# A change to a kernel

A Trainium2 kernel in raw Bass. Each change is traced through the code before it is run; then its result is given, and at the end why.

## The inputs

From the reference program:

~~~python
D_MODEL = 1024
BATCH = 1
SEQ = 1024
DEPTH = 1
N_MIXERS = 2
N_META = 16
CHUNK = 64
FRONT_PAD = CHUNK - N_META
MLSTM_HEADS = 4
MLSTM_DQK = 128
MLSTM_DV = 256
GLA_HEADS = 4
GLA_DK = 128
GLA_DV = 256
GLA_GATE_RANK = 16
GLA_TAU = 16.0
N_GROUPS = 4
EXPERTS_PER_GROUP = 8
N_EXPERTS = N_GROUPS * EXPERTS_PER_GROUP
TOP_K = 2
D_EXPERT = 512
MOE_BLOCK = 128
DEEPNORM_ALPHA = (2.0 * DEPTH) ** 0.25
DEEPNORM_BETA = (8.0 * DEPTH) ** -0.25
LN_EPS = 1e-5
NEG = -1e30
kernel_name = "hybrid_mlstm_gla_hier_moe_deepnorm"
~~~

The reference program's inputs, by name, type and shape:

~~~text
x: float32 [1, 1024, 1024]
meta_tokens: float32 [16, 1024]
l0_w_in: float32 [1024, 3080]
l0_b_gates: float32 [8]
l0_head_norm_w: float32 [1024]
l0_w_out: float32 [1024, 1024]
l0_ln1_g: float32 [1024]
l0_ln1_b: float32 [1024]
l0_w_group: float32 [1024, 4]
l0_b_group: float32 [4]
l0_w_router: float32 [1024, 32]
l0_b_router: float32 [32]
l0_w_gate: float32 [32, 1024, 512]
l0_w_up: float32 [32, 1024, 512]
l0_w_down: float32 [32, 512, 1024]
l0_ln2_g: float32 [1024]
l0_ln2_b: float32 [1024]
l1_w_in: float32 [1024, 3088]
l1_w_gate_up: float32 [16, 512]
l1_b_gate: float32 [512]
l1_head_norm_w: float32 [1024]
l1_w_out: float32 [1024, 1024]
l1_ln1_g: float32 [1024]
l1_ln1_b: float32 [1024]
l1_w_group: float32 [1024, 4]
l1_b_group: float32 [4]
l1_w_router: float32 [1024, 32]
l1_b_router: float32 [32]
l1_w_gate: float32 [32, 1024, 512]
l1_w_up: float32 [32, 1024, 512]
l1_w_down: float32 [32, 512, 1024]
l1_ln2_g: float32 [1024]
l1_ln2_b: float32 [1024]
~~~

## The kernel

This version passes the check below. Parts that the changes do not touch are left out, as marked.

~~~python
import concourse.bass as bass
from concourse import mybir
F32 = mybir.dt.float32
F32R = mybir.dt.float32r
BF16 = mybir.dt.bfloat16
I32 = mybir.dt.int32
U32 = mybir.dt.uint32
ALU = mybir.AluOpType
ACT = mybir.ActivationFunctionType
AX = mybir.AxisListType.X
P = 128
D = 1024
KC = D // P
NMETA = 16
T = 1024
NT = T // P
NG = NT + 1
TA = T + NMETA
# ... lines 19 to 22 left out
ALPHA = 2.0 ** 0.25
EPS = 1e-5
# ... lines 25 to 27 left out
NE = 32
# ... lines 29 to 33 left out
ITEMS = NE + EXTRA
# ... lines 35 to 37 left out
K_TILES = ((0, 3), (3, 6), (6, 8))
# ... lines 39 to 45 left out
def wait(eng, sem, value):
    if isinstance(value, int) and value <= 0:
        return
    eng.wait_ge(sem, value)
def tile_cols(m):
    return slice(NMETA + m * P, NMETA + (m + 1) * P)
def halves(p):
    return slice(p * HALF, (p + 1) * HALF)
def build(nc, hcat, w_in, b_gates, head_norm_w, w_out, ln1_g, ln1_b, w_group, b_group, w_router,
# ... lines 55 to 57 left out
    o_rows = nc.dram_tensor("o_rows", (T, D), F32).ap()
    qk_rows = nc.dram_tensor("qk_rows", (NT, 2, P, H, P), F32).ap()
    h1_dram = nc.dram_tensor("h1_rows", (T, D), F32).ap()
    ys = nc.dram_tensor("expert_rows", (2 * T, D), F32).ap()
# ... lines 62 to 64 left out
    offsets = {}
    def at(name, shape, dt=F32):
        n = 1
        for s in shape[1:]:
            n *= s
        t = nc.alloc_sbuf_tensor_at(name, list(shape), dt, offset=cursor[0])
        offsets[name] = cursor[0]
        cursor[0] += (n * (2 if dt == BF16 else 4) + 31) // 32 * 32
        assert cursor[0] <= nc.sbuf_usable_end, (name, cursor[0])
        return t
    ident = at("ident", [P, P])
# ... lines 76 to 97 left out
    warg = at("warg", [P, NG, H])
    wprev = at("wprev", [P, NG, H])
    bl = at("bl", [H, NG])
    mcar = at("mcar", [H, NG + 1])
    mcl = at("mcl", [H, 2 * NG])
    kTm = at("kTm", [P, H, NMETA])
    bst = at("bst", [P, H, 6])
    bmv = at("bmv", [P, H, 2])
    ep = at("ep", [P, 8, H])
    lst = at("lst", [P, 2, 6])
    lmv = at("lmv", [P, 2, 4])
    lg = at("lg", [P, NT, NL])
    gbc = at("gbc", [P, KC, 2])
    cgb = at("cgb", [P, 2, NL])
    r_iota = at("r_iota", [P, P])
    r_val0 = at("r_val0", [P, 2])
    r_val1 = at("r_val1", [P, NT])
    r_thr = at("r_thr", [P, 8])
    tokrow = at("tokrow", [P, ITEMS], I32)
    dstrow = at("dstrow", [P, ITEMS], I32)
# ... lines 118 to 124 stand in the diff
    frs = at("frs", [P, NT])
    ftmp = at("ftmp", [P, NT])
    slots = cursor[0]
    whi = [at(f"whi{s}", [P, PIECE], F32R) for s in range(2)]
    wlo = [at(f"wlo{s}", [P, PIECE], F32R) for s in range(2)]
    x_at = cursor[0]
    xhi = at("xhi", [P, KC, TA], F32R)
    xlo = at("xlo", [P, KC, TA], F32R)
    work = cursor[0]
    raw = [None, None]
    raw[1] = at("raw1", [P, PIECE])
    raw[0] = at("raw0", [P, PIECE])
    xt_at = cursor[0]
    xt = [at(f"xt{i}", [P, D]) for i in range(2)]
    stage = [at(f"stage{i}", [P, 512]) for i in range(3)]
    gate_at = cursor[0]
    gT = at("gT", [4 * H, NG, P])
    at_ = at("aT", [H, NG, P])
    cm = at("cm", [H, NG, P])
    selpos = at("selpos", [H, H, P])
    cursor[0] = gate_at
    xtm = at("xtm", [NMETA, D])
    cursor[0] = xt_at
    cm_part = [at(f"cm_part{i}", [H, T], BF16) for i in range(3)]
    cursor[0] = offsets["gT"]
    wi = at("wi", [H, T])
    cursor[0] = offsets["aT"]
    wi_part = [at(f"wi_part{i}", [H, T], BF16) for i in range(2)]
    cursor[0] = xt_at + 3 * T * 2
    wi_part.append(at("wi_part2", [H, T], BF16))
    raw_out = [raw[1], nc.alloc_sbuf_tensor_at("raw_out1", [P, PIECE], F32, offset=offsets["wlo1"])]
    cursor[0] = offsets["raw0"]
# ... lines 157 to 163 left out
    assert cursor[0] <= offsets["stage0"]
    cursor[0] = offsets["stage0"]
    g1 = at("g1", [P, D])
    b1 = at("b1", [P, D])
    num = at("num", [P, H, DV + 1])
    osig = [at(f"osig{i}", [P, D]) for i in range(2)]
# ... lines 170 to 173 left out
    def over(t, name, shape, dt=F32):
        return nc.alloc_sbuf_tensor_at(name, list(shape), dt, offset=offsets[t])
    hres = [over(f"qkT{i}", f"hres{i}", [P, D]) for i in range(2)]
    z1 = [over(f"osig{i}", f"z1_{i}", [P, D]) for i in range(2)]
    h1t = [over(f"vext{i}", f"h1t{i}", [P, D]) for i in range(2)]
    h1T = over("cst", "h1T", [P, KC, P])
# ... lines 180 to 184 left out
    cursor[0] = offsets["raw0"]
    xg = [at(f"xg{i}", [P, D]) for i in range(2)]
# ... lines 187 to 192 left out
    yt = [at(f"yt{i}", [P, D]) for i in range(2)]
    tix = [at(f"tix{i}", [P, 1], I32) for i in range(2)]
    dix = [at(f"dix{i}", [P, 1], I32) for i in range(2)]
    cursor[0] = offsets["cm_rows"]
# ... lines 197 to 207 left out
    assert cursor[0] <= offsets["hnw"]
    r_rhsx = [over("r_oh", f"r_rhsx{i}", [P, 2, NT, 2, EXTRA], BF16)[:, i] for i in range(2)]
    cursor[0] = offsets["qsT"]
    r_ohr = [at(f"r_ohr{i}", [P, 2, P], BF16) for i in range(2)]
    r_rhs = [at(f"r_rhs{i}", [P, 2, 2, NE], BF16) for i in range(2)]
    r_junk = at("r_junk", [P, 2, NE])
    r_t1 = at("r_t1", [P, NE])
    r_big = at("r_big", [P, NE])
    r_g4 = at("r_g4", [P, NT, GROUPS])
    r_s = at("r_s", [P, 4, NT])
    cursor[0] = offsets["qsT"]
    r_ohrx = at("r_ohrx", [P, NT, 2, P], BF16)
    cursor[0] = offsets["qsT"]
    r_pr = at("r_pr", [P, NT, 2, NE], BF16)
    r_c8 = at("r_c8", [P, NT, 2, 8])
    assert cursor[0] <= offsets["r_kn"]
    cursor[0] = offsets["yt1"]
    r_cnt = at("r_cnt", [P, NE])
    r_ex8 = at("r_ex8", [P, NE, 8])
    r_e = at("r_e", [1, 3, ITEMS])
    r_cmp = at("r_cmp", [1, EXTRA, NE])
# ... lines 229 to 237 stand in the diff
    N_BANK = (4, 5)
    U_BANK = (6, 7)
    Z_BANK = (0, 1, 4, 5)
    LIST_COLS = slice(0, NE)
    RANK_COLS = slice(64, 64 + NE)
    COUNT_COLS = slice(128, 128 + NE)
    CC_COLS = slice(384, 384 + NL)
    S = {}
    def sem(name):
        if name not in S:
            S[name] = nc.alloc_semaphore(name)
        return S[name]
    first_landed = [sem(f"first_landed{s}") for s in range(4)]
    raw_landed = [sem(f"raw_landed{s}") for s in range(2)]
    out_landed = [sem(f"out_landed{s}") for s in range(2)]
    ex_landed = [[sem(f"ex_landed{k}_{p}") for p in range(2)] for k in range(3)]
    e_hi = [sem(f"e_hi{k}") for k in range(3)]
    e_lo = [sem(f"e_lo{k}") for k in range(3)]
    xt_landed = [sem(f"xt_landed{s}") for s in range(2)]
    stored = [sem(f"stored{s}") for s in range(3)]
    qk_landed = [sem(f"qk_landed{s}") for s in range(2)]
    o_landed = [sem(f"o_landed{s}") for s in range(2)]
    res_landed = [sem(f"res_landed{s}") for s in range(2)]
    h1_stored = [sem(f"h1_stored{s}") for s in range(2)]
    gathered = [sem(f"gathered{s}") for s in range(2)]
# ... lines 263 to 270 stand in the diff
        v_mm v_cp ones_ready kx_mm ks_done ksm_done e_mm ew_done s_mm sw_done b_row_mm qs_done n_mm num_done
        u_mm c_done rs_done nn_done gated_done ot_mm o_hi o_lo y_mm z_done h1_done ht_mm ht_cp lg_mm lg_done
# ... lines 273 to 279 stand in the diff
    down_w = w_down.rearrange("e (p k) n -> e p (k n)", k=FC)
    def piece_src(g):
        return w_in[:, COLS[g] * 512:(COLS[g] + 1) * 512].rearrange("(p k) n -> p k n", k=KC)
    def unit(u):
        if u < Q0:
            return ("o", u // NT, u % NT)
        if u < K0:
            return ("q", (u - Q0) // H, (u - Q0) % H)
        return ("k", (u - K0) // H, (u - K0) % H)
    block = nc.Block()
    block.__enter__()
    VU = [(0, 0), (NT, 0), (0, 1), (NT, 1)] + [(m, q) for m in range(1, NT) for q in range(2)]
    def lo_count(g):
        return 4 + 2 * g
    def units_stored(s, u):
        return 16 * len(range(s, u + 1, 3))
    @block.sync
    def _(sp):
        vec = lambda v, n: v.rearrange("(a n) -> a n", a=1).to_broadcast([n, v.shape[0]])
        def load_piece(g):
# ... lines 300 to 305 left out
        for part in range(4):
            c = slice(part * 1024, (part + 1) * 1024)
# ... lines 308 to 388 left out
        load_expert(0, 0, 2)
        sp.wait_ge(gathered[0], 16)
        load_expert(1, 1, 0)
        sp.wait_ge(N["routed_n"], 1)
        pairs_m1 = sp.value_load(npm1[0:1, 0:1], min_val=NE // 2 - 1, max_val=ITEMS // 2 - 1)
        def expert_of(j):
            return sp.value_load(eidx[0:1, bass.ds(j, 1)], min_val=0, max_val=NE - 1)
        with sp.Fori(0, pairs_m1) as i:
            for par in range(2):
                j = i * 2 + (1 + par)
                e = expert_of(j)
                load_expert(j, e, 1)
                load_expert(i * 2 + (2 + par), expert_of(i * 2 + (2 + par)), 0)
                load_expert(j, e, 2)
        j = pairs_m1 * 2 + 1
        e = expert_of(j)
        load_expert(j, e, 1)
        load_expert(j, e, 2)
        sp.wait_ge(N["g_mm"], pairs_m1 * 4 + 4)
        sp.dma_start(g2, vec(ln2_g, P)).then_inc(N["ln2_in"], 16)
# ... lines 409 to 424 stand in the diff
        g.memset(ident[:], 0.0)
        g.memset(upto[:], 1.0)
        g.memset(selpos[:], 0.0)
        g.memset(sel[:], 0.0)
        g.memset(onesb[:], 1.0)
        g.memset(identb[:], 0.0)
        g.memset(beforeb[:], 1.0)
        g.memset(maskb[:], 0.0)
        pool.drain()
        g.affine_select(out=ident[:], in_=ident[:], compare_op=ALU.not_equal, fill=1.0, base=0, pattern=[[-1, P]], channel_multiplier=1).then_inc(N["consts"], 1)
        g.affine_select(out=identb[:], in_=identb[:], compare_op=ALU.not_equal, fill=1.0, base=0, pattern=[[-1, P]], channel_multiplier=1)
        g.affine_select(out=upto[:], in_=upto[:], compare_op=ALU.is_ge, fill=0.0, base=0, pattern=[[1, P]], channel_multiplier=-1)
        g.affine_select(out=beforeb[:], in_=beforeb[:], compare_op=ALU.is_gt, fill=0.0, base=0, pattern=[[1, P]], channel_multiplier=-1)
        g.affine_select(out=maskb[:], in_=maskb[:], compare_op=ALU.is_ge, fill=NEG, base=0, pattern=[[1, P]], channel_multiplier=-1)
        g.affine_select(out=selpos[:], in_=selpos[:], compare_op=ALU.not_equal, fill=1.0, base=0, pattern=[[-1, H], [0, P]], channel_multiplier=1)
        for i in range(3):
            g.affine_select(out=sel[:], in_=sel[:], compare_op=ALU.not_equal, fill=1.0, base=-H * i, pattern=[[-1, H], [0, P]], channel_multiplier=1)
            pool.drain()
        g.memset(ones[:], 1.0).then_inc(N["consts"], 1)
        g.iota(r_iota[:].bitcast(I32), [[1, P]], base=0, channel_multiplier=0)
# ... lines 445 to 452 left out
        def store(u):
# ... lines 454 to 458 left out
            else:
                t0, t1 = ((0, 4), (4, 8))[a] if kind == "q" else K_TILES[a]
                dst = qk_rows[t0:t1, 0 if kind == "q" else 1, :, b, :].rearrange("n d t -> d n t")
                pool.dma_start(dst, stage[s][:, 0:(t1 - t0) * P].rearrange("d (n t) -> d n t", t=P)).then_inc(stored[s], 16)
# ... lines 463 to 472 left out
        last_token, last_row = pool.to_reg(T - 1), pool.to_reg(2 * T - 1)
        def gather(j, b):
# ... lines 475 to 485 left out
            g.indirect_dma_start(xg[b][:], None, h1_dram[0:T, :], bass.IndirectOffsetOnAxis(rows.bitcast(U32), 0),
                                 bounds_check=last_token, oob_is_err=False).then_inc(gathered[b], 16)
        def scatter(j, b):
            jj = slice(j, j + 1) if isinstance(j, int) else bass.ds(j, 1)
            wait(pool, scattered[b], (j - b) * 8)
            g.tensor_copy(dix[b][:], dstrow[:, jj]).then_inc(dix_ready[b], 2)
            wait(pool, N["y_cp"], j * 2 + 2)
            wait(pool, dix_ready[b], j - b + 2)
            pool.sem_inc(N["pool_passed"], 1)
            g.indirect_dma_start(ys[0:2 * T, :], bass.IndirectOffsetOnAxis(dix[b][:].bitcast(U32), 0), yt[b][:], None,
# ... lines 496 to 514 left out
    def _(act):
        a = nc.scalar
        def hi_count_part(g, part):
            act.wait_ge(raw_landed[g % 2], 16 * (g // 2 + g % 2))
            c = halves(part)
            a.activation(whi[g % 2][:, c], raw[g % 2][:, c], ACT.Copy).then_inc(N["hi_done"], 1)
# ... lines 521 to 523 left out
        def hi_first(part):
            act.wait_ge(first_landed[part], 16)
            c = slice(part * 1024, (part + 1) * 1024)
            a.activation(whi[0][:, c], raw[0][:, c], ACT.Copy).then_inc(N["hi_done"], 1)
        def wo_hi(q, ks_):
            act.wait_ge(out_landed[q], 16)
            act.wait_ge(N["v_mm"], len(VU) - 1 + q)
            for k in ks_:
                c = slice(k * 512, (k + 1) * 512)
                a.activation(whi[q][:, c], raw_out[q][:, c], ACT.Copy, scale=hnw[:, k:k + 1]).then_inc(N["wo_hi"], 1)
        def x_hi(n):
            for q in (2 * n, 2 * n + 1):
                half = q % 2
                act.wait_ge(N["xT_mm"], q + 1)
                a.activation(xhi[:, 4 * half:4 * half + 4, tile_cols(n)], ps[4 + q % 4][:].rearrange("p (k t) -> p k t", k=4), ACT.Copy).then_inc(N["x_hi"], 1)
        def x_hi_meta():
            act.wait_ge(N["xT_mm"], 2 * NT + 1)
            a.activation(xhi[:, :, 0:NMETA], ps[4][:, 0:KC * NMETA].rearrange("p (k t) -> p k t", k=KC), ACT.Copy).then_inc(N["x_hi"], 1)
        def evac(u):
# ... lines 543 to 548 left out
            elif kind == "q":
                a.activation(stage[s][:], ps[s][:], ACT.Copy, scale=QSCALE).then_inc(N["unit_cp"], 1)
            else:
                w = K_SPLIT[grp][1] - K_SPLIT[grp][0]
                m0 = NMETA if grp == 0 else 0
                if grp == 0:
                    a.activation(kTm[:, h, :], ps[s][:, 0:NMETA], ACT.Copy)
                a.activation(stage[s][:, 0:w - m0], ps[s][:, m0:w], ACT.Copy).then_inc(N["unit_cp"], 1)
# ... lines 557 to 561 left out
        a.activation(wg16[:, :, 0:2 * H], wg_raw[:], ACT.Copy).then_inc(N["wg_hi"], 1)
# ... lines 563 to 591 left out
        def v_evac(i):
            m, q = VU[i]
            act.wait_ge(N["v_mm"], i + 1)
            if m == NT:
                act.wait_ge(N["cm_in"], 48)
                act.wait_ge(N["wi_in"], 48)
                a.activation(vext[1][0:NMETA, 2 * q:2 * q + 2, 0:DV], ps[V_BANK[q]][0:NMETA, :].rearrange("p (h d) -> p h d", h=2), ACT.Copy).then_inc(N["v_cp"], 1)
            else:
                wait(act, N["u_mm"], 4 * m if m else 0)
                a.activation(vext[m % 2][:, 2 * q:2 * q + 2, 0:DV], ps[V_BANK[q]][:].rearrange("p (h d) -> p h d", h=2), ACT.Copy).then_inc(N["v_cp"], 1)
        def exps(c):
            act.wait_ge(N["e_mm"], c + 1)
            wait(act, N["n_mm"], 4 * c)
            for h in range(H):
                last = a.activation(ew[:, h, :], ps[F_BANK[0]][:, h * P:(h + 1) * P], ACT.Exp, bias=ga[:, 1 + c, h:h + 1])
            last.then_inc(N["ew_done"], 1)
        def normalise(c):
            act.wait_ge(N["rs_done"], c + 1)
            for h in range(H):
                last = a.activation(num[:, h, 0:DV], num[:, h, 0:DV], ACT.Identity, bias=ep[:, 7, h:h + 1], scale=ep[:, 5, h:h + 1])
            last.then_inc(N["nn_done"], 1)
        def gated_hi(c):
            for q in range(2):
                act.wait_ge(N["ot_mm"], 2 * c + q + 1)
                a.activation(xhi[:, 4 * q:4 * q + 4, tile_cols(c)], ps[U_BANK[q]][:].rearrange("p (k t) -> p k t", k=4), ACT.Copy).then_inc(N["o_hi"], 1)
        def copies(c):
            wait(act, N["gated_done"], c)
            for h in range(H):
                act.wait_ge(N["n_mm"], 4 * c + h + 1)
                a.activation(num[:, h, :], ps[N_BANK[h % 2]][:, 0:DV + 1], ACT.Copy).then_inc(N["num_done"], 1)
        def logit_constants():
            act.wait_ge(N["cc_mm"], 1)
            a.activation(ccs[:], ps[N_BANK[0]][0:2, CC_COLS], ACT.Copy).then_inc(N["cc_cp"], 1)
            for k in range(KC):
                last = a.activation(wgr[:, k, :], wgr[:, k, :], ACT.Copy, scale=gbc[:, k, 0:1])
# ... lines 627 to 654 left out
        def h1_store(i):
            act.wait_ge(N["h1_done"], i + 1)
            act.dma_start(h1_dram[i * P:(i + 1) * P, :], h1t[i % 2][:]).then_inc(h1_stored[i % 2], 16)
        def z_T(i):
            for q in range(2):
# ... lines 660 to 663 left out
                a.activation(h1T[:, 4 * q:4 * q + 4, :], ps[U_BANK[q]][:].rearrange("p (k t) -> p k t", k=4), ACT.Copy).then_inc(N["ht_cp"], 1)
        def hi_expert(j, k, p):
            wait(act, ex_landed[k][p], j * 16 + 16)
            if k == 0:
                wait(act, N["g_mm"], j * 2 + (p - 1))
# ... lines 669 to 672 left out
            a.activation(whi[k][:, halves(p)], raw_e[k][:, halves(p)], ACT.Copy).then_inc(e_hi[k], 1)
        def xg_hi(j, b):
            for q in range(2):
# ... lines 676 to 678 left out
                a.activation(xghi[b][:, 4 * q:4 * q + 4, :].rearrange("p k t -> p (k t)"), ps[q][:], ACT.Copy).then_inc(N["xg_hi"], 1)
        def silu(j):
            wait(act, N["g_mm"], j * 2 + 2)
            wait(act, N["gu_done"], j)
            a.activation(sg[:], ps[2][:], ACT.Silu).then_inc(N["silu_done"], 1)
        def hidden_hi(j):
            wait(act, N["guT_mm"], j + 1)
            wait(act, N["y2_mm"], j * 3)
            a.activation(ghi[:].rearrange("p k t -> p (k t)"), ps[4][:], ACT.Copy).then_inc(N["g_hi"], 1)
        def y_out(j, b, q):
            if q == 0:
                wait(act, scattered[b], (j - b) * 8)
            wait(act, N["y2_mm"], j * 3 + (1 + 2 * q))
            a.activation(yt[b][:, q * 512:(q + 1) * 512], ps[5 + q][:], ACT.Copy).then_inc(N["y_cp"], 1)
        for i in range(NT - 1):
            z_T(i)
            h1_store(i)
        act.wait_ge(N["y_mm"], 2 * NT - 1)
        for p in range(2):
            hi_expert(0, 0, p)
        z_T(NT - 1)
        h1_store(NT - 1)
        for k in (1, 2):
            for p in range(2):
                hi_expert(0, k, p)
        xg_hi(0, 0)
        hi_expert(1, 0, 0)
        xg_hi(1, 1)
        hi_expert(1, 0, 1)
        silu(0)
        act.wait_ge(N["routed_n"], 1)
# ... lines 710 to 726 stand in the diff
            if ahead == 2:
                hi_expert(j + 2, 0, 0)
            if ahead:
                silu(j + 1)
            if ahead == 2:
                hi_expert(j + 2, 0, 1)
# ... lines 733 to 739 stand in the diff
            if ahead:
                hi_expert(j + 1, 2, 1)
        item(0, 0)
        item(1, 1)
        with act.Fori(1, pairs_m1) as i:
            item(i * 2, 0)
# ... lines 746 to 757 stand in the diff
        tt, ts, stt = v.tensor_tensor, v.tensor_scalar, v.scalar_tensor_tensor
# ... lines 759 to 764 stand in the diff
                tt(tmp, y, y, ALU.mult)
                dve.drain()
                stt(tmp, tmp, -0.5, x, ALU.mult, ALU.mult)
                dve.drain()
                stt(y, tmp, 1.5, y, ALU.add, ALU.mult)
                dve.drain()
        def rsqrt_column(y, x, tmp):
            ts(x, x, EPS, None, ALU.add)
            dve.drain()
            ts(y.bitcast(I32), x.bitcast(I32), -0.5, float(0x5F3759DF), ALU.mult, ALU.add)
            ts(x, x, -0.5, None, ALU.mult)
            dve.drain()
            for _ in range(3):
                stt(tmp, y, y, x, ALU.mult, ALU.mult)
                dve.drain()
                stt(y, tmp, 1.5, y, ALU.add, ALU.mult)
                dve.drain()
        def lo(g):
            for part in range(2):
                dve.wait_ge(N["hi_done"], lo_count(g - 1) + part + 1)
                c = halves(part)
                tt(wlo[g % 2][:, c], raw[g % 2][:, c], whi[g % 2][:, c].bitcast(F32), ALU.subtract).then_inc(N["lo_done"], 1)
        def lo_first(part):
            dve.wait_ge(N["hi_done"], part + 1)
            c = slice(part * 1024, (part + 1) * 1024)
            tt(wlo[0][:, c], raw[0][:, c], whi[0][:, c].bitcast(F32), ALU.subtract).then_inc(N["lo_done"], 1)
        def wo_lo(q, ks_):
            for k in ks_:
                dve.wait_ge(N["wo_hi"], KC * q + k + 1)
                c = slice(k * 512, (k + 1) * 512)
                stt(wlo[q][:, c], raw_out[q][:, c], hnw[:, k:k + 1], whi[q][:, c].bitcast(F32), ALU.mult, ALU.subtract).then_inc(N["wo_lo"], 1)
        def x_lo(n):
            for q in (2 * n, 2 * n + 1):
                half = q % 2
                dve.wait_ge(N["x_hi"], q + 1)
                cols = (slice(None), slice(4 * half, 4 * half + 4), tile_cols(n))
                tt(xlo[cols], ps[4 + q % 4][:].rearrange("p (k t) -> p k t", k=4), xhi[cols].bitcast(F32), ALU.subtract).then_inc(N["x_lo"], 1)
# ... lines 802 to 823 left out
        tt(gts[:], rows16[:, :, 0:2 * H], bg[:].unsqueeze(1).to_broadcast([P, NG, 2 * H]), ALU.add)
        dve.drain()
        tt(gts[:], gts[:], rows16[:, :, 2 * H:], ALU.add)
        dve.drain()
        stt(glf[:], gts[:, :, H:2 * H], -1.0, gts[:, :, H:2 * H], ALU.mult, ALU.max).then_inc(N["g_cols"], 1)
        lo(2)
        dve.wait_ge(N["g_logs"], 1)
        ts(gtmp[:], gtmp[:], 1.0, None, ALU.add).then_inc(N["g_cols"], 1)
        dve.wait_ge(N["g_logs"], 2)
        stt(glf[:], gts[:, :, H:2 * H], 0.0, gtmp[:], ALU.min, ALU.subtract).then_inc(N["g_cols"], 1)
# ... lines 834 to 845 left out
        for n in range(NG):
# ... lines 847 to 849 left out
            tt(mcar[:, n + 1:n + 2], bl[:, n:n + 1], cm[:, n, w - 1:w], ALU.add)
# ... lines 851 to 856 left out
        ts(cm_part[0][:], cm_flat, -1.0, None, ALU.mult)
        dve.drain()
        stt(at_[:, 0:NT, :].rearrange("p n t -> p (n t)"), cm_flat, -1.0, cm_part[0][:], ALU.mult, ALU.subtract)
# ... lines 860 to 871 left out
        stt(garg[:, 0, 1:, :], gb[:, 1:, :], -1.0, gcm[:], ALU.mult, ALU.subtract)
# ... lines 873 to 902 left out
        def head_norm(c):
# ... lines 904 to 907 left out
            stt(ep[:, 0, :], den, -1.0, den, ALU.mult, ALU.max)
# ... lines 909 to 920 left out
            rsqrt(ep[:, 6, :], ep[:, 4, :], ep[:, 3, :])
            tt(ep[:, 5, :], ep[:, 6, :], ep[:, 2, :], ALU.mult)
            dve.drain()
            stt(ep[:, 7, :], mean, -1.0, ep[:, 5, :], ALU.mult, ALU.mult).then_inc(N["rs_done"], 1)
# ... lines 925 to 929 left out
        def gated_lo(c):
            for q in range(2):
                dve.wait_ge(N["o_hi"], 2 * c + q + 1)
                cols = (slice(None), slice(4 * q, 4 * q + 4), tile_cols(c))
                tt(xlo[cols], ps[U_BANK[q]][:].rearrange("p (k t) -> p k t", k=4), xhi[cols].bitcast(F32), ALU.subtract).then_inc(N["o_lo"], 1)
        def state(c):
            for h in range(H):
                dve.wait_ge(N["u_mm"], 4 * c + 5 + h)
                stt(cst[:, h, :], cst[:, h, :], wprev[:, 1 + c, h:h + 1], ps[U_BANK[h % 2]][:, 0:DV + 1], ALU.mult, ALU.add).then_inc(N["c_done"], 1)
                if c == NT - 2:
                    wo_lo(0, range(4 + h, 5 + h))
        def residual(i, q):
            s = slice(q * 512, (q + 1) * 512)
# ... lines 943 to 947 left out
            stt(z1[i % 2][:, s], hres[i % 2][:, s], ALPHA, ps[Z_BANK[(2 * i + q) % 4]][:], ALU.mult, ALU.add).then_inc(N["z_done"], 1)
        def norm_sums(i):
# ... lines 950 to 960 left out
            stt(h1t[b][:], z[:], lmv[:, b, 0:1], g1[:], ALU.subtract, ALU.mult)
        def norm_rows(i):
            b = i % 2
            rsqrt_column(lmv[:, b, 2:3], lmv[:, b, 1:2], lmv[:, b, 3:4])
            stt(h1t[b][:], h1t[b][:], lmv[:, b, 2:3], b1[:], ALU.mult, ALU.add).then_inc(N["h1_done"], 1)
# ... lines 966 to 968 left out
        def logit_terms():
# ... lines 970 to 974 left out
            ts(cgb[:, 0, :], cgb[:, 0, :], -1.0, None, ALU.mult)
            tt(cgb[:, 1, :], cgb[:, 1, :], bgr[:], ALU.add)
# ... lines 977 to 979 left out
        def top_two(i):
            b, row = i % 2, lg[:, i, :]
            dve.wait_ge(N["lg_mm"], i + 1)
            stt(row, cgb[:, 0, :], lmv[:, b, 0:1], ps[F_BANK[0]][:, 0:NL], ALU.mult, ALU.add).then_inc(N["lg_done"], 1)
            dve.drain()
            stt(row, row, lmv[:, b, 2:3], cgb[:, 1, :], ALU.mult, ALU.add)
# ... lines 986 to 992 left out
            stt(r_in[:].rearrange("p (g e) -> p g e", g=GROUPS), r_pen[:].unsqueeze(2).to_broadcast([P, GROUPS, PER_GROUP]), NEG,
                row[:, GPAD:].rearrange("p (g e) -> p g e", g=GROUPS), ALU.mult, ALU.add)
# ... lines 995 to 1001 left out
            tt(r_a[:, i, :], r_oh[:, i, 0, :], r_oh[:, i, 1, :], ALU.add).then_inc(N["r_hot"], 1)
            wait(dve, N["list_mm"], i - 1)
            tt(r_rhs[b][:, 0], r_oh[:, i], r_val0[:].unsqueeze(2).to_broadcast([P, 2, NE]), ALU.mult)
            ts(r_rhs[b][:, 1], r_oh[:, i], float(2 * P * i), None, ALU.mult)
            dve.drain()
            tt(r_acum[:, i + 1, :], r_acum[:, i, :], r_a[:, i, :], ALU.add)
        def slots(i):
            dve.wait_ge(N["rk_mm"], i + 1)
            dve.drain()
            for k in range(2):
                stt(r_junk[:, k, :], r_oh[:, i, k, :], 1.0, ps[F_BANK[0]][:, RANK_COLS], ALU.mult, ALU.mult, accum_out=r_rank[:, i, k:k + 1])
# ... lines 1013 to 1016 left out
        def token_rows(bank, cols, at_col):
            n = cols.stop - cols.start
            stt(r_t1[:, 0:n], ps[bank][:, cols], 0.5, r_big[:, 0:n], ALU.is_lt, ALU.mult)
            dve.drain()
            stt(dstrow[:, at_col:at_col + n], ps[bank][:, cols], -1.0, r_t1[:, 0:n], ALU.add, ALU.add)
            dve.drain()
            return ts(tokrow[:, at_col:at_col + n], dstrow[:, at_col:at_col + n], 1, None, ALU.arith_shift_right)
        def item_count():
# ... lines 1025 to 1029 left out
            red(r_ex[:, 0, :], r_ex8[:], ALU.add)
            dve.drain()
            v.tensor_tensor_scan(r_ex[:, 1, :], r_ex[:, 0, :], r_ex[:, 0, :], 0.0, ALU.add, ALU.max)
# ... lines 1033 to 1036 left out
            ts(r_e[:, 2, 0:1], r_ex[0:1, 1, NE - 1:NE], float(NE - 1), None, ALU.add)
            dve.drain()
            red(r_e[:, 1, 0:EXTRA], r_cmp[:], ALU.add)
            v.tensor_copy(npm1[:, 1:2], r_e[:, 2, 0:1])
            dve.drain()
            ts(r_e[:, 0, NE:], r_e[:, 1, 0:EXTRA], float(NE - 1), None, ALU.min)
            ts(npm1[:, 0:1], npm1[:, 1:2], 1, None, ALU.arith_shift_right)
            dve.drain()
            v.tensor_copy(eidx[:], r_e[:, 0, :])
            ts(npm1[:, 2:3], npm1[:, 0:1], -1.0, None, ALU.add).then_inc(N["routed_n"], 1)
        def past_128():
# ... lines 1048 to 1052 left out
            red(flat(r_kn[:, 0]), r_c8[:].rearrange("p n k j -> p (n k) j"), ALU.add)
            red(flat(r_kn[:, 1]), r_pr[:].rearrange("p n k e -> p (n k) e"), ALU.add)
        def past_128_items():
# ... lines 1056 to 1058 left out
            stt(slot, over_c, -float(P), rank, ALU.mult, ALU.add)
            tt(base, base, over_c, ALU.add)
            dve.drain()
            stt(item_x, over_c, 1.0, base, ALU.min, ALU.mult)
            dve.drain()
            tt(r_eq[:].rearrange("p n k j -> p (n k) j"), r_iota[:, 1:EXTRA + 1].unsqueeze(1).to_broadcast([P, 2 * NT, EXTRA]),
               item_x.unsqueeze(2).to_broadcast([P, 2 * NT, EXTRA]), ALU.is_equal)
            dve.drain()
            tt(r_rhsx[0], r_eq[:], r_val0[:].unsqueeze(1).unsqueeze(3).to_broadcast([P, NT, 2, EXTRA]), ALU.mult)
            tt(r_rhsx[1], r_eq[:], r_val1[:].unsqueeze(2).unsqueeze(3).to_broadcast([P, NT, 2, EXTRA]), ALU.mult)
        def past_128_slots():
            slot = r_kn[:, 2].rearrange("p n k -> p (n k)")
            tt(r_ohrx[:].rearrange("p n k s -> p (n k) s"), r_iota[:].unsqueeze(1).to_broadcast([P, 2 * NT, P]), slot.unsqueeze(2).to_broadcast([P, 2 * NT, P]), ALU.is_equal).then_inc(N["rx_done"], 1)
        def rows_past_128():
            dve.wait_ge(N["rx_mm"], 1)
            v.memset(r_big[:], 1e6)
            dve.drain()
            token_rows(U_BANK[1], slice(0, EXTRA), NE).then_inc(N["routed_x"], 1)
        def expert_weights():
            tt(r_g4[:], lg[:, :, 0:GROUPS], r_gv[:, :, 0:1].to_broadcast([P, NT, GROUPS]), ALU.subtract)
            tt(r_s[:, 0, :], r_tv[:, :, 1], r_tv[:, :, 0], ALU.subtract).then_inc(N["w_arg"], 1)
            dve.wait_ge(N["w_exp"], 1)
            red(r_s[:, 2, :], r_g4[:], ALU.add)
            ts(r_s[:, 3, :], r_s[:, 1, :], 1.0, None, ALU.add)
            dve.drain()
            tt(r_s[:, 2, :], r_s[:, 2, :], r_s[:, 3, :], ALU.mult)
            dve.drain()
# ... lines 1086 to 1091 stand in the diff
            weigh(c)
            if c < NT - 1:
                scale_k(c)
            if c == NT - 1:
                wo_lo(1, range(4))
            scale_q(c)
            if c:
                gate_rows(c - 1)
            if c == NT - 1:
                wo_lo(1, range(4, 8))
            if c:
                gated_lo(c - 1)
            if c == NT - 2:
                wo_lo(0, range(4))
            if c < NT - 1:
                state(c)
        head_norm(NT - 1)
        residual(0, 0)
        residual(0, 1)
        gate_rows(NT - 1)
        norm_sums(0)
# ... lines 1113 to 1147 left out
        def xg_lo(j, b):
            for q in range(2):
                wait(dve, N["xg_hi"], j * 2 + (q + 1))
                s = slice(4 * q, 4 * q + 4)
# ... lines 1152 to 1155 left out
            tt(gu[:], sg[:], ps[3][:], ALU.mult).then_inc(N["gu_done"], 1)
        def hidden_lo(j):
            wait(dve, N["g_hi"], j + 1)
            tt(glo[:].rearrange("p k t -> p (k t)"), ps[4][:], ghi[:].rearrange("p k t -> p (k t)").bitcast(F32), ALU.subtract).then_inc(N["g_lo"], 1)
        for k in range(2):
            for p in range(2):
                lo_expert(0, k, p)
        xg_lo(0, 0)
        for p in range(2):
            lo_expert(0, 2, p)
        item_count()
        lo_expert(1, 0, 0)
        xg_lo(1, 1)
        lo_expert(1, 0, 1)
        dve.wait_ge(N["routed_n"], 1)
        pairs_m1 = dve.value_load(npm1[0:1, 0:1], min_val=NE // 2 - 1, max_val=ITEMS // 2 - 1)
        def item(j, b, ahead=2):
            times_up(j)
            if ahead:
                lo_expert(j + 1, 1, 0)
# ... lines 1176 to 1181 stand in the diff
                lo_expert(j + 1, 1, 1)
            if ahead == 2:
                lo_expert(j + 2, 0, 0)
                lo_expert(j + 2, 0, 1)
                xg_lo(j + 2, b)
            if ahead:
                lo_expert(j + 1, 2, 0)
                lo_expert(j + 1, 2, 1)
            if isinstance(j, int) and j < 3:
                (past_128, past_128_items, past_128_slots)[j]()
        for j in range(4):
            item(j, j % 2)
        with dve.Fori(2, pairs_m1) as i:
            item(i * 2, 0)
# ... lines 1196 to 1222 stand in the diff
        def mm3(out, lh, ll, rh, rl, first, last):
            t.matmul(out, lh, rh, start=first, stop=False)
            t.matmul(out, lh, rl, start=False, stop=False)
            return t.matmul(out, ll, rh, start=False, stop=last)
        def chunked(w):
            return w[:].rearrange("p (k n) -> p k n", k=KC)
        def x_T(n):
            pe.wait_ge(xt_landed[n % 2], 16 * (n // 2 + 1))
            xv = xt[n % 2][:].rearrange("p (m k) -> p k m", k=KC)
            for half in range(2):
                q = 2 * n + half
                wait(pe, N["x_lo"], q - 3)
                for k in range(4):
                    last = t.transpose(ps[4 + q % 4][:, k * P:(k + 1) * P], xv[:, 4 * half + k, :], ident[:])
                last.then_inc(N["xT_mm"], 1)
        def x_T_meta():
            pe.wait_ge(N["xm_landed"], 16)
            xv = xtm[:].rearrange("p (m k) -> p k m", k=KC)
            pe.wait_ge(N["x_lo"], 2 * NT - 3)
            for k in range(KC):
                last = t.transpose(ps[4][:, k * NMETA:(k + 1) * NMETA], xv[:, k, :], ident[0:NMETA, 0:NMETA])
# ... lines 1244 to 1253 left out
        def qk_unit(u):
# ... lines 1255 to 1258 left out
            wh, wl, hc = chunked(whi[slot]), chunked(wlo[slot]), slice(h * DQ, (h + 1) * DQ)
# ... lines 1260 to 1273 left out
        def gate_tokens():
            pe.wait_ge(N["grow_cp"], 1)
            for n in range(NG):
                last = t.transpose(ps[6][:, n * 4 * H:(n + 1) * 4 * H], gT[:, n, :], ident[0:4 * H, 0:4 * H])
# ... lines 1278 to 1281 left out
        def a_by_head():
            pe.wait_ge(N["g_cols"], 4)
            for n in range(NT):
                t.transpose(ps[4 + n // 4][0:H, (n % 4) * P:(n % 4 + 1) * P], ga[:, n + 1, :], ident[:])
            t.transpose(ps[3][0:H, 0:NMETA], ga[0:NMETA, 0, :], ident[0:NMETA, 0:NMETA])
# ... lines 1287 to 1290 left out
        def maxima():
            pe.wait_ge(N["m_rows"], 1)
            for n in range(NT):
                t.transpose(ps[6][:, n * H:(n + 1) * H], cm[:, n + 1, :], ident[0:H, 0:H])
# ... lines 1295 to 1332 left out
        def values(i, ks_=range(KC)):
            m, q = VU[i]
            c = slice(0, NMETA) if m == NT else tile_cols(m)
# ... lines 1336 to 1363 left out
        def keys(c):
            pe.wait_ge(N["ew_done"], c + 1)
            for h in range(H):
                last = t.transpose(ps[F_BANK[0]][:, h * DQ:(h + 1) * DQ], qkT[c % 2][:, 1, h, :], ident[:])
# ... lines 1368 to 1375 left out
        def meta_state():
            pe.wait_ge(N["gate_exp"], 1)
            pe.wait_ge(N["unit_cp"], UNITS)
            for h in range(H):
                last = t.transpose(ps[F_BANK[0]][0:NMETA, h * DQ:(h + 1) * DQ], kTm[:, h, :], ident[:])
# ... lines 1381 to 1387 left out
        def attend(c):
            pe.wait_ge(N["qs_done"], c + 1)
            pe.wait_ge(N["v_cp"], VU.index((c, 1)) + 1)
# ... lines 1391 to 1403 left out
        def gated_T(c):
# ... lines 1405 to 1407 left out
            for q in range(2):
                wait(pe, N["o_lo"], 2 * c + q - 1)
                for k in range(4):
                    last = t.transpose(ps[U_BANK[q]][:, k * P:(k + 1) * P], gv[:, 4 * q + k, :], ident[:])
# ... lines 1412 to 1428 left out
        def z_T(i):
# ... lines 1430 to 1433 left out
            for q in range(2):
                for k in range(4):
                    last = t.transpose(ps[U_BANK[q]][:, k * P:(k + 1) * P], zv[:, 4 * q + k, :], ident[:])
# ... lines 1437 to 1531 left out
        def rows_T(j, b):
# ... lines 1533 to 1535 left out
            for q in range(2):
                for k in range(4):
                    last = t.transpose(ps[q][:, k * P:(k + 1) * P], xv[:, 4 * q + k, :], ident[:])
                last.then_inc(N["xgT_mm"], 1)
        def up_or_gate(j, b, k, bank, done, chunks=range(KC)):
            wh = whi[k][:].rearrange("p (k n) -> p k n", k=KC)
            wl = wlo[k][:].rearrange("p (k n) -> p k n", k=KC)
            for kk in chunks:
# ... lines 1544 to 1546 left out
                if kk % 4 == 3:
                    last.then_inc(done, 1)
        def gate_begin(j, b):
            wait(pe, N["xg_lo"], j * 2 + 2)
            wait(pe, N["silu_done"], j)
            up_or_gate(j, b, 0, 2, N["g_mm"], range(0, 3))
        def gate_end(j, b):
            up_or_gate(j, b, 0, 2, N["g_mm"], range(3, KC))
# ... lines 1555 to 1557 left out
        def hidden_T(j):
# ... lines 1559 to 1561 left out
            for k in range(FC):
                last = t.transpose(ps[4][:, k * P:(k + 1) * P], gv[:, k, :], ident[:])
            last.then_inc(N["guT_mm"], 1)
        def down(j):
            wait(pe, N["g_lo"], j + 1)
            wait(pe, N["y_cp"], j * 2)
            wh = whi[2][:].rearrange("p (k n) -> p k n", k=FC)
            wl = wlo[2][:].rearrange("p (k n) -> p k n", k=FC)
            for q in range(2):
                c = slice(q * 512, (q + 1) * 512)
# ... lines 1572 to 1580 left out
                gate_begin(j + 1, 1 - b)
            hidden_T(j)
            if isinstance(j, int) and j == 3:
                list_past_128()
            if ahead:
                gate_end(j + 1, 1 - b)
            if ahead == 2:
                rows_T(j + 2, b)
            down(j)
        pe.wait_ge(N["routed"], 1)
        pe.wait_ge(N["lg_done"], NT)
        rows_T(0, 0)
        gate_begin(0, 0)
        gate_end(0, 0)
        rows_T(1, 1)
        pe.wait_ge(N["routed_n"], 1)
        pairs_m1 = pe.value_load(npm1[0:1, 0:1], min_val=NE // 2 - 1, max_val=ITEMS // 2 - 1)
        for j in range(4):
            item(j, j % 2)
        with pe.Fori(2, pairs_m1) as i:
            item(i * 2, 0)
# ... lines 1602 to 1607 stand in the diff
        "b_router", "w_gate", "w_up", "w_down", "ln2_g", "ln2_b"]
def kernel(x, meta_tokens, **params):
    import numpy as np
    import concourse.bacc as bacc
    from concourse.bass_utils import run_bass_kernel_spmd
    nc = bacc.Bacc("TRN2", target_bir_lowering=False, num_devices=1)
    x = np.asarray(x)
    rows = np.concatenate([np.asarray(meta_tokens), x[0]])
    arrays = {"hcat": rows}
    args = [nc.dram_tensor("hcat", rows.shape, F32, kind="ExternalInput").ap()]
    for name in _INS:
        arrays["l0_" + name] = np.ascontiguousarray(params["l0_" + name])
        args.append(nc.dram_tensor("l0_" + name, arrays["l0_" + name].shape, F32, kind="ExternalInput").ap())
    out = nc.dram_tensor("out", (T, D), F32, kind="ExternalOutput").ap()
    build(nc, *args, out)
    r = run_bass_kernel_spmd(nc, [arrays], core_ids=[0])
    return r.results[0]["out"].reshape(1, T, D)
~~~

## The check

Each version is built for the chip and then run in the instruction-level simulator with its race detector on. The run must end, and the outputs must be finite and agree with the reference within bounds. A version can fail by a data race, a semaphore race, a deadlock, NaN or inf, wrong values, a read of memory that it has not written, or a refusal by the build. The simulator fills memory that was never written with NaN and refuses most reads of bytes that still belong to an earlier tile.

## Change 1, to the kernel above

~~~diff
--- before.py
+++ after.py
@@ -118,7 +118,7 @@
     eidx = at("eidx", [1, ITEMS], I32)
     npm1 = at("npm1", [1, 4], I32)
     wts = at("wts", [P, NT, 2])
-    fsum = at("fsum", [P, NT])
+    fsum = at("fsum", [P, NT, 2])
     fneg = at("fneg", [P, NT])
     fsq = at("fsq", [P, NT])
     fvar = at("fvar", [P, NT])
@@ -229,9 +229,11 @@
     assert cursor[0] <= offsets["tix0"]
     hh = [over(("raw1", "whi0")[n // 4], f"hh{n}", [P, 4, D])[:, n % 4, :] for n in range(NT)]
     yy = [over(("raw_up", "raw_down", "whi1", "wlo1")[n // 2], f"yy{n}", [P, 2, 2, D])[:, n % 2] for n in range(NT)]
-    ln2_gb = over("wlo0", "ln2_gb", [P, 4, D])
+    ln2_gb = over("wlo0", "ln2_gb", [P, 2, D])
     g2, b2 = ln2_gb[:, 0, :], ln2_gb[:, 1, :]
-    PAIR = 2
+    diags = nc.alloc_sbuf_tensor_at("diags", [P, 11, P], F32, offset=offsets["wlo0"] + 2 * D * 4)
+    BY_PE = (1, 3, 4, 6, 7)
+    SUM_BANK = {1: (0, 1), 3: (2, 3), 4: (4, 7), 6: (5, 6), 7: (0, 1)}
     ps = [nc.alloc_psum_tensor(f"bank{i}", [P, 512], F32) for i in range(8)]
     V_BANK = (0, 1)
     F_BANK = (2, 3)
@@ -263,8 +265,7 @@
     tix_ready = [sem(f"tix_ready{s}") for s in range(2)]
     dix_ready = [sem(f"dix_ready{s}") for s in range(2)]
     scattered = [sem(f"scattered{s}") for s in range(2)]
-    y_landed = [sem(f"y_landed{n}") for n in range(NT)]
-    h_landed = [sem(f"h_landed{n}") for n in range(NT)]
+    rows_landed = [sem(f"rows_landed{n}") for n in range(NT)]
     names = """wg_in small_in xm_landed ln1_in consts xT_mm x_hi x_lo wg_hi wg_lo wo_hi wo_lo grow_mm grow_cp
         gtok_mm g_cols g_logs b_mm aT_mm m_rows mb_mm g_arg gate_exp
         wi_arg wi_exp cm_split wi_split cm_in wi_in hi_done lo_done unit_mm unit_cp
@@ -273,7 +274,7 @@
         cc_mm cc_cp cc_out cc_in wg_scaled r_hot rk_mm r_slot list_mm cnt_mm routed routed_n
         rx_done rx_mm routed_x w_arg w_exp pool_passed
         xgT_mm xg_hi xg_lo g_mm silu_done u2_mm gu_done guT_mm g_hi g_lo y2_mm y_cp
-        ln2_in f_scaled f_sum f_sq f_out out_stored""".split()
+        ln2_in f_scaled diag_in second_landed f_mm f_sum f_mean f_sq f_out out_stored""".split()
     N = {n: sem(n) for n in names}
     gate_w = w_gate.rearrange("e (p k) n -> e p (k n)", k=KC)
     up_w = w_up.rearrange("e (p k) n -> e p (k n)", k=KC)
@@ -409,16 +410,24 @@
         sp.dma_start(b2, vec(ln2_b, P)).then_inc(N["ln2_in"], 16)
         for n in range(NT):
             t0 = n * P
-            sp.dma_start(hh[n], h1_dram[t0:t0 + P, :]).then_inc(h_landed[n], 16)
+            sp.dma_start(hh[n], h1_dram[t0:t0 + P, :]).then_inc(rows_landed[n], 16)
         for s in range(2):
             sp.wait_ge(scattered[s], pairs_m1 * 16 + 16)
         for n in range(NT):
+            sp.wait_ge(rows_landed[n], 16)
+        for k in range(2):
+            sp.dma_start(yy[0][:, k, :], ys[0:2 * P, :].rearrange("(p a) d -> a p d", a=2)[k]).then_inc((rows_landed[0], N["second_landed"])[k], 16)
+        for n in range(1, NT):
             t0 = n * P
-            sp.dma_start(yy[n].rearrange("p a d -> p (a d)"), ys[2 * t0:2 * (t0 + P), :].rearrange("(p a) d -> p (a d)", a=2)).then_inc(y_landed[n], 16)
-        for n in range(NT):
+            sp.dma_start(yy[n].rearrange("p a d -> p (a d)"), ys[2 * t0:2 * (t0 + P), :].rearrange("(p a) d -> p (a d)", a=2)).then_inc(rows_landed[n], 16)
+        for n in range(NT - 1):
             sp.wait_ge(N["f_out"], n + 1)
             sp.dma_start(out[n * P:(n + 1) * P, :], yy[n][:, 0, :]).then_inc(N["out_stored"], 16)
-        sp.wait_ge(N["out_stored"], 16 * NT)
+        for q in range(2):
+            sp.wait_ge(N["f_out"], NT + q)
+            c = slice(q * 512, (q + 1) * 512)
+            sp.dma_start(out[T - P:T, c], yy[NT - 1][:, 0, c]).then_inc(N["out_stored"], 16)
+        sp.wait_ge(N["out_stored"], 16 * (NT + 1))
     @block.gpsimd
     def _(pool):
         g = nc.gpsimd
@@ -710,17 +719,16 @@
         pairs_m1 = act.value_load(npm1[0:1, 0:1], min_val=NE // 2 - 1, max_val=ITEMS // 2 - 1)
         def scale_rows(tiles):
             for n in tiles:
-                act.wait_ge(h_landed[n], 16)
+                act.wait_ge(rows_landed[n], 16)
                 a.activation(hh[n], hh[n], ACT.Copy, scale=ALPHA).then_inc(N["f_scaled"], 1)
         def item(j, b, ahead=2):
             if ahead:
                 hi_expert(j + 1, 1, 0)
                 hi_expert(j + 1, 1, 1)
             if not ahead:
-                scale_rows(range(0, 4))
+                scale_rows((0, 2))
             hidden_hi(j)
             if not ahead:
-                scale_rows(range(4, 6))
                 act.wait_ge(N["w_arg"], 1)
                 a.activation(r_g4[:], r_g4[:], ACT.Exp)
                 a.activation(r_s[:, 1, :], r_s[:, 0, :], ACT.Exp).then_inc(N["w_exp"], 1)
@@ -733,7 +741,7 @@
                 xg_hi(j + 2, b)
             y_out(j, b, 0)
             if not ahead:
-                scale_rows(range(6, 8))
+                scale_rows((5,))
             if ahead:
                 hi_expert(j + 1, 2, 0)
             y_out(j, b, 1)
@@ -746,12 +754,26 @@
             item(i * 2 + 1, 1)
         item(pairs_m1 * 2, 0, ahead=1)
         item(pairs_m1 * 2 + 1, 1, ahead=0)
-        def squares(m):
-            for n in range(m, m + PAIR):
-                act.wait_ge(N["f_sum"], m // PAIR + 1)
-                a.activation(yy[n][:, 0, :], hh[n], ACT.Square, bias=fneg[:, n:n + 1], accum_out=fsq[:, n:n + 1]).then_inc(N["f_sq"], 1)
-        for m in range(0, NT, PAIR):
-            squares(m)
+        def squares(n, done):
+            act.wait_ge(N["f_mean"], done)
+            a.activation(yy[n][:, 0, :], hh[n], ACT.Square, bias=fneg[:, n:n + 1], accum_out=fsq[:, n:n + 1]).then_inc(N["f_sq"], 1)
+        def sums_out(n):
+            for q in range(2):
+                act.wait_ge(N["f_mm"], 2 * BY_PE.index(n) + q + 1)
+                a.activation(hh[n][:, q * 512:(q + 1) * 512], ps[SUM_BANK[n][q]][:], ACT.Copy, accum_out=fsum[:, n, q:q + 1]).then_inc(N["f_sum"], 1)
+        squares(0, 1)
+        sums_out(1)
+        squares(2, 2)
+        squares(1, 3)
+        sums_out(3)
+        squares(3, 4)
+        squares(5, 5)
+        sums_out(4)
+        squares(4, 6)
+        sums_out(6)
+        squares(6, 7)
+        sums_out(7)
+        squares(7, 8)
     @block.vector
     def _(dve):
         v = nc.vector
@@ -759,6 +781,8 @@
         def rsqrt(y, x, tmp):
             ts(x, x, EPS, None, ALU.add)
             dve.drain()
+            newton_rsqrt(y, x, tmp)
+        def newton_rsqrt(y, x, tmp):
             ts(y.bitcast(I32), x.bitcast(I32), -0.5, float(0x5F3759DF), ALU.mult, ALU.add)
             dve.drain()
             for _ in range(3):
@@ -1086,6 +1110,14 @@
             v.reciprocal(wts[:, :, 0], r_s[:, 2, :])
             dve.drain()
             tt(wts[:, :, 1], wts[:, :, 0], r_s[:, 1, :], ALU.mult)
+        def weight_diagonals(j):
+            dve.drain()
+            dve.wait_ge(N["g_mm"], j * 2 + 2)
+            ts(diags[:, 0, :], ident[:], ALPHA, None, ALU.mult)
+            for i, n in enumerate(BY_PE):
+                for k in range(2):
+                    last = ts(diags[:, 1 + 2 * i + k, :], ident[:], wts[:, n, k:k + 1], None, ALU.mult)
+            last.then_inc(N["diag_in"], 1)
         for c in range(NT):
             if c:
                 head_norm(c - 1)
@@ -1176,6 +1208,7 @@
             hidden_lo(j)
             if not ahead:
                 expert_weights()
+                weight_diagonals(j)
             if isinstance(j, int) and j == 3:
                 rows_past_128()
             if ahead:
@@ -1196,27 +1229,57 @@
             item(i * 2 + 1, 1)
         item(pairs_m1 * 2, 0, ahead=1)
         item(pairs_m1 * 2 + 1, 1, ahead=0)
-        for m in range(0, NT, PAIR):
-            pair = slice(m, m + PAIR)
-            for n in range(m, m + PAIR):
-                dve.wait_ge(N["f_scaled"], n + 1)
-                dve.wait_ge(y_landed[n], 16)
-                stt(hh[n], yy[n][:, 0, :], wts[:, n, 0:1], hh[n], ALU.mult, ALU.add)
-            dve.drain()
-            for n in range(m, m + PAIR):
-                stt(hh[n], yy[n][:, 1, :], wts[:, n, 1:2], hh[n], ALU.mult, ALU.add, accum_out=fsum[:, n:n + 1])
-            dve.drain()
-            ts(fneg[:, pair], fsum[:, pair], -1.0 / D, None, ALU.mult).then_inc(N["f_sum"], 1)
-            dve.drain()
-            for n in range(m, m + PAIR):
-                dve.wait_ge(N["ln2_in"], 32)
-                stt(yy[n][:, 1, :], hh[n], fneg[:, n:n + 1], g2, ALU.add, ALU.mult)
-            dve.wait_ge(N["f_sq"], m + PAIR)
-            ts(fvar[:, pair], fsq[:, pair], 1.0 / D, None, ALU.mult)
-            dve.drain()
-            rsqrt(frs[:, pair], fvar[:, pair], ftmp[:, pair])
-            for n in range(m, m + PAIR):
-                stt(yy[n][:, 0, :], yy[n][:, 1, :], frs[:, n:n + 1], b2, ALU.mult, ALU.add).then_inc(N["f_out"], 1)
+        def expert_sum(n):
+            dve.wait_ge(N["f_scaled"], (0, 2, 5).index(n) + 1)
+            dve.wait_ge(rows_landed[n], 32)
+            stt(hh[n], yy[n][:, 0, :], wts[:, n, 0:1], hh[n], ALU.mult, ALU.add)
+            dve.drain()
+            if n == 0:
+                dve.wait_ge(N["second_landed"], 16)
+            stt(hh[n], yy[n][:, 1, :], wts[:, n, 1:2], hh[n], ALU.mult, ALU.add, accum_out=fsum[:, n, 0:1])
+            dve.drain()
+            ts(fneg[:, n:n + 1], fsum[:, n, 0:1], -1.0 / D, None, ALU.mult).then_inc(N["f_mean"], 1)
+        def mean_by_pe(n):
+            dve.wait_ge(N["f_sum"], 2 * BY_PE.index(n) + 2)
+            ts(fneg[:, n:n + 1], fsum[:, n, 0:1], fsum[:, n, 1:2], -1.0 / D, ALU.add, ALU.mult).then_inc(N["f_mean"], 1)
+        def centred(n):
+            dve.drain()
+            stt(yy[n][:, 1, :], hh[n], fneg[:, n:n + 1], g2, ALU.add, ALU.mult)
+        def spread(m):
+            cols = slice(m, m + 4)
+            dve.wait_ge(N["f_sq"], m + 4)
+            ts(fvar[:, cols], fsq[:, cols], 1.0 / D, EPS, ALU.mult, ALU.add)
+            dve.drain()
+            newton_rsqrt(frs[:, cols], fvar[:, cols], ftmp[:, cols])
+        def final(n, c=slice(0, D)):
+            stt(yy[n][:, 0, c], yy[n][:, 1, c], frs[:, n:n + 1], b2[:, c], ALU.mult, ALU.add).then_inc(N["f_out"], 1)
+        dve.wait_ge(N["ln2_in"], 32)
+        expert_sum(0)
+        centred(0)
+        expert_sum(2)
+        mean_by_pe(1)
+        centred(2)
+        centred(1)
+        mean_by_pe(3)
+        centred(3)
+        expert_sum(5)
+        spread(0)
+        final(0)
+        final(1)
+        mean_by_pe(4)
+        centred(4)
+        centred(5)
+        final(2)
+        final(3)
+        mean_by_pe(6)
+        centred(6)
+        mean_by_pe(7)
+        centred(7)
+        spread(4)
+        for n in range(4, NT - 1):
+            final(n)
+        for q in range(2):
+            final(NT - 1, slice(q * 512, (q + 1) * 512))
     @block.tensor
     def _(pe):
         t = nc.tensor
@@ -1602,6 +1665,29 @@
             item(i * 2 + 1, 1)
         item(pairs_m1 * 2, 0, ahead=1)
         item(pairs_m1 * 2 + 1, 1, ahead=0)
+        def residual_in(n):
+            pe.wait_ge(rows_landed[n], 16)
+            for q in range(2):
+                t.matmul(ps[SUM_BANK[n][q]][:], diags[:, 0, :], hh[n][:, q * 512:(q + 1) * 512], start=True, stop=False)
+        def experts_in(n):
+            pe.wait_ge(rows_landed[n], 32)
+            for q in range(2):
+                for k in range(2):
+                    last = t.matmul(ps[SUM_BANK[n][q]][:], diags[:, 1 + 2 * BY_PE.index(n) + k, :], yy[n][:, k, q * 512:(q + 1) * 512], start=False, stop=k == 1)
+                last.then_inc(N["f_mm"], 1)
+        pe.wait_ge(N["diag_in"], 1)
+        residual_in(1)
+        residual_in(3)
+        residual_in(4)
+        pe.wait_ge(N["y_cp"], pairs_m1 * 4 + 4)
+        residual_in(6)
+        experts_in(1)
+        experts_in(3)
+        pe.wait_ge(N["f_sum"], 2)
+        residual_in(7)
+        experts_in(4)
+        experts_in(6)
+        experts_in(7)
     block.__exit__(None, None, None)
     dma_ok.__exit__(None, None, None)
 _INS = ["w_in", "b_gates", "head_norm_w", "w_out", "ln1_g", "ln1_b", "w_group", "b_group", "w_router",
~~~

### Trace

1. The diff, hunk by hunk.
- `fsum` grows from [P,8] to [P,8,2].
- `ln2_gb` shrinks to [P,2,D]. `diags` [P,11,P] is placed at `wlo0` + 8192, and `BY_PE` and `SUM_BANK` are new.
- `y_landed` and `h_landed` merge into `rows_landed`. New semaphores are `diag_in`, `second_landed`, `f_mm` and `f_mean`.
- SP waits for every `hh`, splits the `yy[0]` load and splits the last store.
- ACT scales only tiles 0, 2, 5 and gains `sums_out`. `squares` goes tile by tile.
- DVE gains `newton_rsqrt`, `weight_diagonals` and a new tail.
- PE gains the diagonal matmuls on banks 0 to 7.

2. Space. `fsum` adds 32 bytes to everything behind it. The total cannot be formed because many allocations are left out. `wlo0` holds PIECE fp32; a piece is KC*512 = 4096 columns, so 16384 bytes. `ln2_gb` takes 0 to 8192, and `diags` takes 11*128*4 = 5632, ending at 13824. It stays inside the slot and clear of g2 and b2.

3. Does `diags` overwrite gate weights still being read? `wlo[0]` feeds `up_or_gate(..., k=0)`, which increments `g_mm` at kk = 3 and 7, two per item. `dve.wait_ge(N["g_mm"], j * 2 + 2)` with the last j = 2*pairs_m1+1 gives 4*pairs_m1+4, the end of the final gate. That gate is issued in the previous item, so the wait does not depend on anything DVE has yet to do. Earlier DVE writes to `wlo[0]` precede those matmuls.

4. Are `wts` visible to the diagonals? The last write, `tt(wts[:, :, 1], ...)`, has no drain of its own, but `weight_diagonals` opens with `dve.drain()`. The `[P,1]` scalars are fp32. The eleven outputs are indices 0 and 1 to 10. `last.then_inc(N["diag_in"], 1)` sits on the last one, and the Trainium skill's PSUM page calls the VectorE queue strict FIFO.

5. `rows_landed`: can two loads mix in one count? The `hh` load adds 16. SP then runs `sp.wait_ge(rows_landed[n], 16)` for all eight before issuing any `yy` load, so 32 can only mean both. For tile 0 the first half raises 16 to 32 and the second goes to `second_landed`, which DVE waits for before `yy[0][:, 1, :]`. The source `"(p a) d -> a p d"`[k] picks rows 2p+k, the layout the whole load gave. The partial-count hazard in the Trainium skill's DMA page is avoided.

6. PSUM, bank by bank, at the first `residual_in`. PE waits `diag_in`.
- Banks 0 and 1 held the xg transposes; the last gate waited on `xg_lo`, which follows `xg_hi`.
- Bank 3 is last read by `times_up` on DVE. Bank 2 is read by `silu`, whose order before `times_up` sits in left-out lines; `sg` is an operand of `gu`.
- Bank 4 is read by `hidden_hi` and then by `hidden_lo`, which waits `g_hi`. The drain in `weight_diagonals` follows both.
- Bank 7 was read by DVE in `rows_past_128` at j = 3, earlier on DVE.
- Banks 5 and 6 belong to `y_out`; `residual_in(6)` comes after `y_cp` >= 4*pairs_m1+4, and 2*(2*pairs_m1+2) is exactly that.
- Tile 7 reuses 0 and 1 after `f_sum` >= 2, which is both halves of `sums_out(1)`.

7. Accumulation groups. Each bank holds one open group: `start=True` for the residual, then two `start=False` matmuls per half covering the same 512 columns and 128 partitions. The first clears the bits of only its own bank. Tile 7 begins again after tile 1 was evacuated. Operands are fp32 on both sides, 512 output columns, one bank. Off-diagonal zeros multiply finite rows: `hh` and `yy` are fully loaded.

8. `f_mm` order. PE runs experts 1, 3, 4, 6, 7, two increments each, matching `BY_PE.index`. `sums_out(4)` wants 5 and 6, and the third tile brings those. ACT overwrites `hh[n]` halves only after `f_mm`. Both residual matmuls of that tile precede the expert ones, and matmuls complete in program order.

9. `f_mean` order on DVE: 0, 2, 1, 3, 5, 4, 6, 7 give 1 to 8. ACT asks (0,1) (2,2) (1,3) (3,4) (5,5) (4,6) (6,7) (7,8). These agree. `f_sum` is raised for 1, 3, 4, 6, 7, matching 2, 4, 6, 8, 10.

10. Does `spread(0)` read the right columns? It waits `f_sq` >= 4, and the first four squares are 0, 2, 1, 3, which are columns 0 to 3. `spread(4)` waits 8, which is all of them. EPS is added in the `ts`, then a drain, then `newton_rsqrt`, whose loop ends in a drain.

11. Overwrites in `yy`. `squares(n)` writes slot 0 after `f_mean`: for PE tiles that follows `f_sum`, hence `f_mm`, hence PE's reads; for 0, 2, 5 the two `stt` are drained. `centred` writes slot 1 under the same order and opens with a drain, which also settles `fneg`. `final` overwrites slot 0 after the `f_sq` wait.

12. Could the three engines lock? PE stops at `f_sum` >= 2, which needs `sums_out(1)`, which needs `squares(0,1)`, which needs `expert_sum(0)`. That needs `f_scaled` 1, raised by ACT in the last item, and the loads. ACT's `squares(5,5)` needs `expert_sum(5)`, placed before `spread(0)`, and `scale_rows((5,))` was third, matching `.index(n) + 1`. Then `mean_by_pe(4)` needs `experts_in(4)`, behind `residual_in(7)` only. In the last item ACT waits on `hh` 0 and 2, whose loads need only `g_mm`. No cycle appears.

13. Stores. `f_out` counts 0 to 6 as 1 to 7, then the two halves of tile 7 as 8 and 9. SP waits n+1 and `NT + q`, and ends at 16*9.

14. Legality of new operands: ACT and PE touch PSUM, while DVE works in SBUF. `ts(fneg, fsum0, fsum1, -1/D, add, mult)` pairs a pointer scalar with an immediate and gives -(sum)/D. Copy with an accumulator is an ordinary ACTIVATE output.

15. Weighing. No fault was found on the printed lines. The riskiest new access is PE reopening banks 0 and 1 for tile 7, closed by `pe.wait_ge(N["f_sum"], 2)`. Next comes `diags` in `wlo0`, closed by the `g_mm` wait. What stays open is the unseen space total, 32 bytes larger. The forecast is a pass.

Verdict before the run: it passes the check (chance of passing: 88 in 100).

### Result

The version passed the check.

## Why change 1 passed

A near version failed with a semaphore race:

~~~text
SemaphoreRace: DVE (I-3412) waits for semaphore $141 rows_landed0 >= 32, which can be met by SP (I-588) (incremented it to 32) and also by SP (I-589) (incremented it to 48): on hardware the wait may pass after either.
~~~

From that version to this one:

~~~diff
--- before.py
+++ after.py
@@ -275,5 +275,5 @@
         rx_done rx_mm routed_x w_arg w_exp pool_passed
         xgT_mm xg_hi xg_lo g_mm silu_done u2_mm gu_done guT_mm g_hi g_lo y2_mm y_cp
-        ln2_in f_scaled diag_in f_mm f_sum f_mean f_sq f_out out_stored""".split()
+        ln2_in f_scaled diag_in second_landed f_mm f_sum f_mean f_sq f_out out_stored""".split()
     N = {n: sem(n) for n in names}
     gate_w = w_gate.rearrange("e (p k) n -> e p (k n)", k=KC)
@@ -417,5 +417,5 @@
             sp.wait_ge(rows_landed[n], 16)
         for k in range(2):
-            sp.dma_start(yy[0][:, k, :], ys[0:2 * P, :].rearrange("(p a) d -> a p d", a=2)[k]).then_inc(rows_landed[0], 16)
+            sp.dma_start(yy[0][:, k, :], ys[0:2 * P, :].rearrange("(p a) d -> a p d", a=2)[k]).then_inc((rows_landed[0], N["second_landed"])[k], 16)
         for n in range(1, NT):
             t0 = n * P
@@ -1235,5 +1235,6 @@
             stt(hh[n], yy[n][:, 0, :], wts[:, n, 0:1], hh[n], ALU.mult, ALU.add)
             dve.drain()
-            dve.wait_ge(rows_landed[n], 32 + 16 * (n == 0))
+            if n == 0:
+                dve.wait_ge(N["second_landed"], 16)
             stt(hh[n], yy[n][:, 1, :], wts[:, n, 1:2], hh[n], ALU.mult, ALU.add, accum_out=fsum[:, n, 0:1])
             dve.drain()
~~~

The easiest place to break was the count on `rows_landed[0]`. The change lets one semaphore per tile carry the `hh` load and the expert rows, and splits the rows of tile 0 into two DMAs.

In the near version both halves incremented `rows_landed[0]`. The `hh` load gives 16, so SP I-588 brings 32 and I-589 brings 48. Both are issued after `sp.wait_ge(rows_landed[n], 16)`, with no wait between them. The message states the rule: the wait of DVE I-3412 for `>= 32` can be met by either. That wait stands before the read of `yy[0][:, 0, :]`, so the second half could release it before the first has landed. The Trainium skill's DMA page gives the same hazard: two DMAs in flight on one semaphore can fill each other's count.

Here `(rows_landed[0], N["second_landed"])[k]` gives each half its own semaphore. After SP's wait for 16, only the first half can make 32. `dve.wait_ge(N["second_landed"], 16)` guards the read of `yy[0][:, 1, :]`. The other tiles have one row load each, so their 32 is unambiguous too. The run confirms this version in the simulator only; a chip run was not run.

The trace in hindsight. The forecast was right. Step 5 decided it: it found that 32 "can only mean both" and that the second half goes to `second_landed`, though step 15 ranked the reopening of banks 0 and 1 as the greater risk. Recounted, steps 3, 8, 9, 12 and 13 hold: 4*pairs_m1+4 for `g_mm`, ten `f_mm`, eight `f_mean`, nine stores. The order of `silu` before `times_up` in step 6 rested on left-out lines, as did the space total of step 2; the pass settles the space, and no race on bank 2 was reported. Step 4 leaned on a FIFO queue for `diag_in`; the simulator accepted it, and the chip was not run.

To carry over. When a load is split into several DMAs, or semaphores are merged, list every increment that can be in flight at each wait, and check that only one set of completions can reach the waited value.
